# A change to a kernel

A Trainium2 kernel in Tile. Each change is traced through the code before it is run; then its result is given, and at the end why.

## The inputs

From the reference program:

~~~python
D_MODEL = 1024
BATCH = 1
SEQ = 512
DEPTH = 1
CHUNK = 64
N_META = 16
Q_BLOCK = 128
N_PAD = Q_BLOCK - N_META
PREFIX = N_PAD + N_META
MIX_WIDTH = D_MODEL
RET_HEADS = 4
RET_DV = (MIX_WIDTH // 2) // RET_HEADS
RET_DK = RET_DV // 2
FOX_HEADS = 8
FOX_DH = (MIX_WIDTH // 2) // FOX_HEADS
D_FF = 2816
CONV_W = 3
ROPE_BASE = 10000.0
EPS = 1e-6
NEG = -1e30
RET_QK = RET_HEADS * RET_DK
RET_V = RET_HEADS * RET_DV
FOX_W = FOX_HEADS * FOX_DH
SPLIT_POINTS = (RET_QK, 2 * RET_QK, 2 * RET_QK + RET_V, 2 * RET_QK + 2 * RET_V,
                2 * RET_QK + 2 * RET_V + FOX_W, 2 * RET_QK + 2 * RET_V + 2 * FOX_W,
                2 * RET_QK + 2 * RET_V + 3 * FOX_W)
IN_WIDTH = 2 * RET_QK + 2 * RET_V + 3 * FOX_W + FOX_HEADS
GRID_W = 64
CTX_LEN = 256
N_HEADS = 16
Q_RANK = 256
KV_RANK = 128
NOPE_DIM = 64
ROPE_DIM = 32
V_DIM = 64
ROPE_THETA = 10000.0
ATTN_SCALE = (NOPE_DIM + ROPE_DIM) ** -0.5
CONV_CH = D_MODEL
CONV_WIDTH = 31
CONV_HALF = CONV_WIDTH // 2
def setup_inputs(seed=0):
    out = dict(first_inputs(seed))
    for name, value in second_inputs(seed + 1).items():
        if name != "x":
            out[name + "_2"] = value
    return out
def setup_inputs(seed=0):
    import zlib
    import numpy as np
    out = dict(_drawn_inputs(seed))
    spreads = {}
    factors = {'ret_norm_g': 3.005,
     'conv_b': 2.776,
     'ctx_2': 3.897,
     'norm1_g_2': 6.185,
     'q_norm_g_2': 8.0,
     'kv_norm_g_2': 8.0,
     'conv_b_2': 42.561,
     'conv_ln_g_2': 27.794,
     'conv_ln_b_2': 51.421,
     'final_g_2': 8.187,
     'norm2_g_2': 4.949}
    for name, (base, spread) in spreads.items():
        noise = np.random.default_rng([zlib.crc32(name.encode()), seed]).standard_normal(out[name].shape)
        drawn = base * np.exp(spread * noise) if base else spread * noise
        out[name] = __import__('jax').numpy.asarray(drawn.astype(out[name].dtype))
    for name, factor in factors.items():
        out[name] = (out[name] * factor).astype(out[name].dtype)
    return out
~~~

## The kernel

This version passes the check below. Parts that the changes do not touch are left out, as marked.

~~~python
from contextlib import ExitStack
import numpy as np
import concourse.bass as bass
import concourse.tile as tile
from concourse import mybir
F32 = mybir.dt.float32
F32R = mybir.dt.float32r
BF16 = mybir.dt.bfloat16
F16 = mybir.dt.float16
I32 = mybir.dt.int32
U32 = mybir.dt.uint32
AF = mybir.ActivationFunctionType
ALU = mybir.AluOpType
AX = mybir.AxisListType
P = 128
D = 1024
KT = 8
SEQ = 512
NM = 16
NT = SEQ + NM
H1 = NT // 2
C0 = 12
NF = NT - C0
H2 = NF // 2
NCV = 15
EPS = 1e-6
NFF = 22
def f(ap):
    return ap.bitcast(F32)
class Kern:
    def __init__(self, ctx, tc, a, out):
        self.ctx, self.tc, self.nc, self.a, self.out = ctx, tc, tc.nc, a, out
        self.n = 0
        self.bg = []
        self.ssacc = {}
        self.pre = []
    def t(self, pool, shape, dt, tag, bufs=1):
        self.n += 1
        return pool.tile(shape, dt, tag=tag, name=f"{tag}_{self.n}", bufs=bufs)
    def setup(self):
        nc = self.nc
        ctx, tc = self.ctx, self.tc
        self.cp = ctx.enter_context(tc.tile_pool(name="cp", bufs=1))
        self.wp = ctx.enter_context(tc.tile_pool(name="wp", bufs=1))
        self.gp = ctx.enter_context(tc.tile_pool(name="gp", bufs=1))
        self.ident = self.const("ident", "c_ident")
        self.ones = self.t(self.cp, [P, P], F32, "ones")
        nc.vector.memset(self.ones, 1.0)
        self.zero = self.t(self.cp, [P, 8], F32, "zero")
        nc.vector.memset(self.zero, 0.0)
    def psum(self, stack, name, **tags):
        self.pp = stack.enter_context(self.tc.tile_pool(name=name, bufs=1, space=bass.MemoryType.PSUM))
        self.ptags = tags
    def pt(self, tag):
        banks, bufs = self.ptags[tag]
        return self.t(self.pp, [P, 512] if banks == 1 else [P, banks, 512], F32, "ps" + tag, bufs=bufs)
    def const(self, tag, name):
        src = self.a[name]
        t = self.t(self.cp, list(src.shape), src.dtype, tag)
        self.nc.sync.dma_start(t, src)
        return t
    def sub(self, eng, dst, x, hi):
        if eng == "pool":
            self.nc.gpsimd.tensor_tensor(dst, x, f(hi), op=ALU.subtract)
        else:
            self.nc.vector.tensor_tensor(dst, x, f(hi), op=ALU.subtract)
    def split(self, src, hi, lo, hi_eng="act", lo_eng="dve"):
        nc = self.nc
        if hi_eng == "act":
            nc.scalar.activation(hi, src, AF.Copy)
        else:
            nc.vector.tensor_copy(hi, src)
        self.sub(lo_eng, lo, src, hi)
    def prefetch(self, src, lo_eng="dve"):
        self.pre.append((src.tensor.name, src.offset, self.load_w(src, lo_eng, pre=True)))
    def load_w(self, src, lo_eng="dve", pre=False):
        if self.pre and not pre:
            name, off, w = self.pre.pop(0)
            assert (name, off) == (src.tensor.name, src.offset)
            return w
        n = 1
        for s in src.shape[1:]:
            n *= s
        assert n <= 1024
        raw = self.t(self.wp, [P, 1024], F32, "wraw", bufs=3)
        hi = self.t(self.wp, [P, 1024], F32R, "whi", bufs=2)
        lo = self.t(self.wp, [P, 1024], F32R, "wlo", bufs=2)
        shp = list(src.shape[1:])
        def v(t):
            t = t[:, :n]
            if len(shp) == 2:
                t = t.rearrange("p (a b) -> p a b", b=shp[1])
            return t
        self.nc.sync.dma_start(v(raw), src)
        self.split(raw[:, :n], hi[:, :n], lo[:, :n], lo_eng=lo_eng)
        return v(hi), v(lo)
    def mm3(self, outs, wh, wl, xh, xl, first, last):
        nc = self.nc
        for o, c in outs:
            nc.tensor.matmul(o, wh, xh[:, c], start=first, stop=False)
        for o, c in outs:
            nc.tensor.matmul(o, wh, xl[:, c], start=False, stop=False)
        for o, c in outs:
            nc.tensor.matmul(o, wl, xh[:, c], start=False, stop=last)
    def lin(self, outs, w, xh, xl, ks=None, first=True, last=True):
        wh, wl = w
        ks = ks if ks is not None else [(k, k) for k in range(wh.shape[1])]
        for i, (kw, kx) in enumerate(ks):
            self.mm3(outs, wh[:, kw], wl[:, kw], xh[:, kx], xl[:, kx],
                     first and i == 0, last and i == len(ks) - 1)
    def warm(self, fn):
        t = self.t(self.cp, [P, 1], F32, "warm")
        self.nc.scalar.activation(t, self.ones[:, :1], fn)
    def offs(self, n):
        m = 1 if n <= 512 else 2
        h = n // m
        o = [0] if h <= P else sorted(set(list(range(0, h - P + 1, P)) + [h - P]))
        return [(b, h * b, x, min(h, P)) for b in range(m) for x in o]
    def newton(self, pool, v, dst):
        nc = self.nc
        nc.scalar.activation(dst, v, AF.Sqrt)
        nc.vector.reciprocal(dst, dst)
        u = self.t(pool, [P, 8], F32, "nwu", bufs=2)[:v.shape[0], :v.shape[1]]
        nc.vector.tensor_tensor(u, v, dst, op=ALU.mult)
        nc.vector.scalar_tensor_tensor(u, u, -0.5, dst, op0=ALU.mult, op1=ALU.mult)
        nc.vector.scalar_tensor_tensor(dst, u, 1.5, dst, op0=ALU.add, op1=ALU.mult)
    def bank(self, pt, b):
        return pt[:, b] if len(pt.shape) == 3 else pt
    def ss_mm(self, ss, sq, first, last):
        o = self.offs(sq.shape[-1])
        rows, nb = o[0][3], len(o)
        c = self.bank(ss, 0)[:rows]
        if first:
            self.nc.tensor.matmul(c[:, :nb], self.ones[:, :rows], self.zero[:, :nb], start=True, stop=False)
        for i, (_, h, x, m) in enumerate(o):
            self.nc.tensor.matmul(c[:, i:i + 1], sq[:, h + x:h + x + m], self.ones[:, 0:1], start=False, stop=False)
        if last:
            self.nc.tensor.matmul(c[:, :nb], self.ones[:, :rows], self.zero[:, :nb], start=False, stop=True)
    def rstd_cols(self, ss, n, scale, pool):
        o = self.offs(n)
        v = self.t(pool, [P, 8], F32, "nwv", bufs=2)[:o[0][3], :len(o)]
        y = self.t(pool, [P, 8], F32, "nwy", bufs=2)[:o[0][3], :len(o)]
        self.nc.vector.tensor_scalar(v, self.bank(ss, 0)[:o[0][3], :len(o)], scale, EPS, op0=ALU.mult, op1=ALU.add)
        self.newton(pool, v, y)
        return y
    def row(self, dst, ps, y, n):
        nc = self.nc
        for i, (b, h, x, m) in enumerate(self.offs(n)):
            nc.tensor.matmul(self.bank(ps, b)[:, x:x + m], y[:, i:i + 1].to_broadcast([m, P]), self.ident[:m, :m],
                             start=True, stop=True)
        if n <= 512:
            nc.scalar.activation(dst, self.bank(ps, 0)[:, :n], AF.Copy)
        else:
            nc.scalar.activation(dst.rearrange("p (a b) -> p a b", a=2), ps[:, :, :n // 2], AF.Copy)
    def rstd(self, dst, ss, scale, pool):
        n = dst.shape[1]
        self.row(dst, ss, self.rstd_cols(ss, n, scale, pool), n)
    def ss_add(self, pool, ss, xk, k, n, gain=None, tag="sa", wd=NT):
        nc = self.nc
        w = xk.shape[-1]
        if k in (0, n - 1):
            sq = self.t(pool, [P, wd], F32, tag, bufs=2)[:, :w]
        else:
            sq = self.t(pool, [P, NT], F32, "nt", bufs=2)[:, :w]
        if gain is None:
            nc.scalar.activation(sq, xk, AF.Square)
        else:
            nc.scalar.activation(sq, xk, AF.Square, scale=gain)
        if k == 0:
            self.ssacc[tag] = sq
        elif k < n - 1:
            nc.vector.tensor_tensor(self.ssacc[tag], self.ssacc[tag], sq, op=ALU.add)
        if k == n - 2:
            self.ss_mm(ss, self.ssacc[tag], True, False)
        if k == n - 1:
            self.ss_mm(ss, sq, False, True)
    def norm_out(self, pool, x, rs, gain, hi, lo, bias=None, nk=KT):
        nc = self.nc
        n = x.shape[2]
        for k in range(nk):
            tmp = self.t(pool, [P, NT], F32, "nt", bufs=2)[:, :n]
            nc.vector.scalar_tensor_tensor(tmp, x[:, k], gain[:, k:k + 1], rs, op0=ALU.mult, op1=ALU.mult)
            if bias is None:
                self.split(tmp, hi[:, k], lo[:, k])
            else:
                nc.scalar.activation(hi[:, k], tmp, AF.Identity, bias=bias[:, k:k + 1])
                nc.vector.scalar_tensor_tensor(lo[:, k], tmp, bias[:, k:k + 1], f(hi[:, k]),
                                               op0=ALU.add, op1=ALU.subtract)
    def bg_run(self, n):
        for _ in range(n):
            if self.bg:
                self.bg.pop(0)()
# ... lines 193 to 201 left out
            def job(e, cb=cb, dst=dst):
                raw = self.t(self.wp, [P, 1024], F32, "wraw", bufs=3)
                nc.sync.dma_start(raw, a["w_mod"][e])
                scr = self.t(pool, [P, D], BF16, "scr")
                nc.vector.scalar_tensor_tensor(scr, raw, 1.0, cb, op0=ALU.mult, op1=ALU.mult,
                                               accum_out=dst[:, e:e + 1])
            for e in range(n):
                self.bg.append(lambda e=e, job=job: job(e))
    def block1(self):
# ... lines 211 to 220 left out
        ap = stack.enter_context(tc.tile_pool(name="attn", bufs=1))
        self.psum(stack, "psa", A=(2, 2), B=(1, 2), C=(2, 1))
        hT = self.t(self.gp, [P, KT, NT], F32, "X")
        ss = self.pt("A")
# ... lines 225 to 228 left out
        rs = self.t(ap, [P, NT], F32, "rs")
# ... lines 230 to 232 left out
        def h2(x):
            return x.rearrange("p (a b) -> p a b", a=2)
        def proj(src):
            w = self.load_w(src)
            pt = self.pt("C")
            self.lin([(pt[:, i, :H1], o2[i]) for i in range(2)], w, hh, hl)
            return pt[:, :, :H1]
# ... lines 240 to 279 left out
        ss = self.pt("C")
# ... lines 281 to 290 left out
        rs = self.t(self.cp, [P, NF], F32, "rsf")
# ... lines 292 to 296 left out
        fp = stack.enter_context(tc.tile_pool(name="ffn", bufs=1))
# ... lines 298 to 358 left out
    def ctx_load(self):
        t = self.t(self.gp, [P, KT, NT], F32, "X").rearrange("p a b -> p (a b)")
        h = self.t(self.gp, [P, KT * NT], F32R, "Z")
        def v(x, i):
            return x[:, KT * 256 * i:KT * 256 * (i + 1)].rearrange("p (a b) -> p a b", a=KT)
        cx = v(t, 0)
        self.nc.sync.dma_start(cx, self.a["ctxT"])
        return cx, v(h, 0), v(h, 1)
    def ctx_norm(self, pool, ctx):
        cx, ch, cl = ctx
        ss = self.pt("A")
        for k in range(KT):
            self.ss_add(pool, ss, cx[:, k], k, KT, tag="g")
        rs = self.t(pool, [P, 256], F32, "rc")
        self.rstd(rs, ss, 1.0 / D, pool)
        self.norm_out(pool, cx, rs, self.ac, ch, cl, bias=self.modc[:, 0:8])
    def ctx_proj(self, ctx):
        _, ch, cl = ctx
        self.ckr = self.t(self.cp, [P, 2, 256], F32, "ckr")
        for i, w in enumerate(("w2_ckv", "w2_kr")):
            pt = self.pt("A")
            self.lin([(pt[:, 0, :256], slice(0, 256))], self.load_w(self.a[w]), ch, cl)
            self.nc.scalar.activation(self.ckr[:, i], pt[:, 0, :256], AF.Copy)
# ... lines 382 to 425 left out
    def fox(self, ap, proj, h2, mh, ml, tt):
        nc, a = self.nc, self.a
        K = self
# ... lines 429 to 438 left out
            def __init__(s):
                s.qm = K.t(ap, [P, 8, 4], F32, "qm")
                s.km = K.t(ap, [P, 4, NM], F32, "km")
                nc.gpsimd.memset(s.qm, 0.0)
                s.q, s.k = {}, {}
# ... lines 444 to 463 left out
            def unit(s, p, hs, tp):
                h = 2 * p + hs
                r = slice(64 * hs, 64 * hs + 64)
                qh, ql = s.q[h]
                kh, kl = s.k[p]
                vh, vl = s.v
                nb = 2 * tp + 2
                pth = K.t(ap, [P, 4, 256], F32R, "u0", bufs=2)
                ptl = K.t(ap, [P, 4, 256], F32R, "u1", bufs=2)
                pmh = K.t(ap, [NM, 256], F32R, "pmh")
                pml = K.t(ap, [NM, 256], F32R, "pml")
                nc.gpsimd.memset(f(pth[:, nb - 1, :P]), 0.0)
                nc.gpsimd.memset(f(ptl[:, nb - 1, :P]), 0.0)
                for i2 in range(2):
                    i = 2 * tp + i2
                    c = NM + P * i
                    ns = c + P
                    sp = K.pt("A")
                    cols = [(0, 0, ns)] if ns <= 512 else [(0, 0, H1), (1, H1, H1)]
                    lg = [(sp[:, b, :w], slice(x, x + w)) for b, x, w in cols]
                    for o, x in lg:
                        nc.tensor.matmul(o, qh[:, c:c + P], kh[:, x], start=True, stop=False)
                    for o, x in lg:
                        nc.tensor.matmul(o, qh[:, c:c + P], kl[:, x], start=False, stop=False)
                    for o, x in lg:
                        nc.tensor.matmul(o, ql[:, c:c + P], kh[:, x], start=False, stop=False)
                    b, _, w = cols[-1]
                    nc.tensor.matmul(sp[:, b, w - P:w], identb, mask_b, start=False, stop=False)
                    for o, x in lg:
                        nc.tensor.matmul(o, selr[:, h:h + 1].to_broadcast([P, P]), K.cc[:, x], start=False, stop=True)
                    view = sp[:, :len(cols), :w]
                    mx = K.t(ap, [P, 1], F32, "mx", bufs=4)
                    nc.vector.tensor_reduce(mx, view, op=ALU.max, axis=AX.XY, negate=True)
                    pr = K.t(ap, [P, NT], F32, "pr", bufs=2)
                    sm = K.t(ap, [P, 1], F32, "smx", bufs=4)
                    nc.scalar.activation(pr[:, :ns].rearrange("p (a b) -> p a b", a=len(cols)), view, AF.Exp,
                                         bias=mx, accum_out=sm)
                    nc.vector.reciprocal(sm, sm)
                    nc.vector.tensor_scalar(pr[:, :ns], pr[:, :ns], sm, None, op0=ALU.mult)
                    tq = K.pt("B")
                    for j in range(i + 1):
                        cj = tt[j + 1][0]
                        nc.tensor.transpose(tq[:, j * P:j * P + P], pr[:, cj:cj + P], K.ident)
                    cs = slice(i2 * P, i2 * P + P)
                    K.split(tq[:, :(i + 1) * P].rearrange("p (a b) -> p a b", b=P), pth[:, :i + 1, cs], ptl[:, :i + 1, cs])
                    tm = K.pt("B")
                    nc.tensor.transpose(tm[:NM, :P], pr[:, :NM], K.ident)
                    K.split(tm[:NM, :P], pmh[:, cs], pml[:, cs])
                op = K.pt("B")[:, :256]
                vs = slice(P * p, P * p + P)
                for n_, (x, y) in enumerate(((vh, pmh), (vh, pml), (vl, pmh))):
                    nc.tensor.matmul(op, x[:NM, 0, vs], y, start=n_ == 0, stop=False)
                for j in range(nb):
                    for n_, (x, y) in enumerate(((vh, pth), (vh, ptl), (vl, pth))):
                        nc.tensor.matmul(op, x[:, j + 1, vs], y[:, j], start=False, stop=j == nb - 1 and n_ == 2)
                c = slice(4 + 256 * tp, 260 + 256 * tp)
                K.split(op[r], mh[r, 4 + p, c], ml[r, 4 + p, c])
            def meta(s):
                K.fox_meta(ap, s.qm, s.km, s.v[0], s.v[1], mh, ml)
# ... lines 523 to 537 left out
        cp = self.pt("B")
# ... lines 539 to 550 left out
        pt = self.t(ap, [P, 4], F32, "ptm")
# ... lines 552 to 564 left out
    def retention(self, ap, proj, vproj, h2, g_ret, mh, ml, tt):
# ... lines 566 to 576 left out
            nc.vector.tensor_tensor(h2(r1), x1, h2(cs["cq"]), op=ALU.mult)
# ... lines 578 to 582 left out
            nc.vector.tensor_tensor(h2(t2), x2, h2(cs["cq"]), op=ALU.mult)
# ... lines 584 to 587 left out
        sgm = self.t(ap, [P, 4, 4], F32, "sgm")
        def finish(o, n, sg, h):
            sq = self.t(ap, [P, 512], F32, "nt", bufs=2)[:, :n]
            nc.scalar.activation(sq, o, AF.Square)
            ss = self.pt("B")
            self.ss_mm(ss, sq, True, True)
            rs = self.t(ap, [P, 512], F32, "rs")[:, :n]
            self.rstd(rs, ss, 1.0 / P, ap)
            return rs
        def head(h):
# ... lines 598 to 629 left out
            for j in (0, 2, 3, 4, 1):
                cj, nj = tt[j]
                if j == 0:
                    pieces = [(0, C0, 4), (1, NM, 512)]
                else:
                    q0 = min(cj, NT - 256)
                    pieces = [(1, q0, NT - q0)]
                for b, q0, n in pieces:
                    sp = self.pt("B")[:nj, :n]
                    nc.tensor.matmul(sp, kst[:, cj:cj + nj], qhi[:, q0:q0 + n], start=True, stop=False)
                    nc.tensor.matmul(sp, kst[:, cj:cj + nj], qlo[:, q0:q0 + n], start=False, stop=True)
                    sd = self.t(ap, [P, 1024], F32, "u0", bufs=2)[:, :512]
                    if j == 0:
                        dd = dm[:, 0:4] if b == 0 else dm[:, 4:]
                    else:
                        d0 = P - (cj - q0)
                        dd = dt_[:, d0:d0 + n]
# ... lines 647 to 649 left out
                    sh = sh[:, :512]
                    self.split(sd[:nj, :n], sh[:nj, :n], sl[:nj, :n], lo_eng="pool")
                    o = op[:, 0, :4] if b == 0 else op[:, 1, q0 - NM:]
                    for n_, (x, y) in enumerate(((rvh, sh), (rvh, sl), (rvl, sh))):
                        nc.tensor.matmul(o, x[:nj, j, vs], y[:nj, :n], start=j == 0 and n_ == 0,
                                         stop=(j == 1 or b == 0) and n_ == 2)
            nc.scalar.activation(om[:, h], op[:, 0, :4], AF.Copy)
            prg = proj(a["w_rg"][h])
            sg = self.t(ap, [P, NT], F32, "pr", bufs=2)
            nc.scalar.activation(h2(sg), prg, AF.Silu)
            nc.gpsimd.tensor_copy(sgm[:, h], sg[:, C0:NM])
            o = op[:, 1]
            rs = finish(o, 512, None, h)
            nc.vector.scalar_tensor_tensor(rs, rs, g_ret[:, h:h + 1], sg[:, NM:], op0=ALU.mult, op1=ALU.mult)
            mx = self.t(ap, [P, 512], F32, "nt", bufs=2)
            nc.vector.tensor_tensor(mx, o, rs, op=ALU.mult)
            self.split(mx, mh[:, h, 4:], ml[:, h, 4:])
        return head
    def block2(self, res, r1, r2):
        nc, a, tc = self.nc, self.a, self.tc
        x = res[:, :, 4:NF]
        qg = self.const("qg", "q_norm_g")
        kg = self.const("kg", "kv_norm_g")
        cb = self.const("cb2", "conv_b_2")
        lng = self.const("lng", "conv_ln_g")
        lnb = self.const("lnb", "conv_ln_b")
        mod, modc = self.mod, self.modc
        inner = ExitStack()
        bi = inner.enter_context(tc.tile_pool(name="bi", bufs=1))
        self.psum(inner, "psb", A=(2, 2), B=(1, 2), C=(1, 1), F=(1, 1))
        cw = self.t(bi, [P, KT, 31], F32, "cw2")
        nc.sync.dma_start(cw, a["conv_w_2"])
        hh = self.t(self.gp, [P, KT, NT], F32R, "X")[:, :, :SEQ]
        hl = self.t(self.gp, [P, KT, NT], F32R, "Z")[:, :, :SEQ]
        KC = SEQ + 256
        kb = [self.t(bi, [P, 4, KC], F32R, f"kb{i}") for i in range(2)]
        pt0 = self.t(bi, [P, 12, 256], F32R, "pt0")
        self.norm_out(bi, x, r2, self.a1, hh, hl, bias=mod[:, 0:8])
        xs = self.xs_dram
        nc.scalar.dma_start(xs, x)
        yt = self.t(self.gp, [P, KT * NT], F32R, "Y")
        zs = self.zs_dram
        pts = [(pt0[:, :6], pt0[:, 6:]), (yt[:, 0:1536].rearrange("p (a b) -> p a b", a=6), yt[:, 1536:3072].rearrange("p (a b) -> p a b", a=6))]
        lat = slice(0, SEQ)
        def proj(src):
            w = self.load_w(src)
            pt = self.pt("A")
            self.lin([(pt[:, 0], lat)], w, hh, hl)
            return pt[:, 0]
        pl = proj(a["w2_ckv"])
        pc = self.ckr[:, 0]
        sq = self.t(bi, [P, KC], F32, "pr", bufs=3)
        nc.scalar.activation(sq[:, lat], pl, AF.Square)
        nc.scalar.activation(sq[:, SEQ:], pc, AF.Square)
        ss = self.pt("A")
        self.ss_mm(ss, sq, True, True)
        rs = self.t(bi, [P, KC], F32, "pr", bufs=3)
        self.rstd(rs, ss, 1.0 / P, bi)
        ckv = self.t(bi, [P, KC], F32, "ckv")
        nc.vector.scalar_tensor_tensor(ckv[:, lat], pl, kg[:, 0:1], rs[:, lat], op0=ALU.mult, op1=ALU.mult)
        nc.vector.scalar_tensor_tensor(ckv[:, SEQ:], pc, kg[:, 0:1], rs[:, SEQ:], op0=ALU.mult, op1=ALU.mult)
        ckh = self.t(bi, [P, KC], F32R, "ckh")
        ckl = self.t(bi, [P, KC], F32R, "ckl")
        self.split(ckv, ckh, ckl)
        c4 = self.t(bi, [P, SEQ], F32, "qh", bufs=2)
        nc.sync.dma_start(c4, a["c_c4"])
        s4 = self.t(bi, [P, SEQ], F32, "ql", bufs=2)
        nc.sync.dma_start(s4, a["c_s4"])
        pt = proj(a["w2_kr"])
        pt2 = proj(a["w2_krs"])
# ... lines 720 to 725 left out
        for i in range(2):
            for x_, r in ((0, slice(64, 128)), (1, slice(0, 64))):
                self.split(kr[r], kb[i][r, 2 * x_], kb[i][r, 2 * x_ + 1])
        cq = self.t(bi, [P, 2, SEQ], F32, "cq")
        ss = self.pt("B")
        for e in range(2):
            pt = proj(a["w2_cq"][e])
            nc.vector.tensor_copy(cq[:, e], pt)
            self.ss_add(bi, ss, cq[:, e], e, 2, tag="y", wd=SEQ + 30)
        rs = self.t(bi, [P, SEQ], F32, "rs")
        self.rstd(rs, ss, 1.0 / 256, bi)
        cqh = self.t(bi, [P, 2, SEQ], F32R, "cqh")
        cql = self.t(bi, [P, 2, SEQ], F32R, "cql")
        for e in range(2):
            nc.vector.scalar_tensor_tensor(cq[:, e], cq[:, e], qg[:, e:e + 1], rs, op0=ALU.mult, op1=ALU.mult)
            self.split(cq[:, e], cqh[:, e], cql[:, e])
        cse = [self.t(bi, [P, SEQ], F32, f"cs{x}") for x in range(2)]
        for x_ in range(2):
            nc.sync.dma_start(cse[x_], a["c_cs"][:, x_])
        taps = []
        def conv_g(ct):
            w = self.load_w(a["w2_conv"][8 + ct])
            pg = self.pt("F")
            self.lin([(pg, lat)], w, hh, hl)
            y = self.t(bi, [P, SEQ + 30], F32, "y", bufs=2)
            nc.gpsimd.memset(y[:, :15], 0.0)
            nc.gpsimd.memset(y[:, 15 + SEQ:], 0.0)
            nc.scalar.activation(y[:, 15:15 + SEQ], pg, AF.Sigmoid)
            ys[ct] = y
        def conv_a(ct):
            w = self.load_w(a["w2_conv"][ct])
            pa = self.pt("F")
            self.lin([(pa, lat)], w, hh, hl)
            y = ys[ct]
            nc.vector.tensor_tensor(y[:, 15:15 + SEQ], pa, y[:, 15:15 + SEQ], op=ALU.mult)
            zc = self.t(bi, [P, SEQ], F32, "z", bufs=2)
            zp = self.t(bi, [P, 2, SEQ], F32, "zp")
            def tap(i):
                for j in range(2 * i, min(2 * i + 2, NCV)):
                    if j == 0:
                        nc.vector.tensor_scalar(zc, y[:, :SEQ], cw[:, ct, 0:1], cb[:, ct:ct + 1], op0=ALU.mult, op1=ALU.add)
                    else:
                        nc.vector.scalar_tensor_tensor(zc, y[:, j:j + SEQ], cw[:, ct, j:j + 1], zc, op0=ALU.mult, op1=ALU.add)
                for j in range(NCV + 2 * i, min(NCV + 2 * i + 2, 31)):
                    zj = zp[:, 0] if j == NCV else zp[:, 1]
                    nc.gpsimd.tensor_tensor(zj, y[:, j:j + SEQ], cw[:, ct, j:j + 1].to_broadcast([P, SEQ]), op=ALU.mult)
                    if j > NCV:
                        nc.gpsimd.tensor_tensor(zp[:, 0], zp[:, 0], zj, op=ALU.add)
                if i == 7:
                    nc.gpsimd.tensor_tensor(zc, zc, zp[:, 0], op=ALU.add)
                    nc.gpsimd.dma_start(zs[:, ct], zc)
            for i in range(8):
                taps.append(lambda i=i: tap(i))
        def small_w(src, n, tag):
            raw = self.t(bi, [P, n], F32, tag + "r")
            nc.sync.dma_start(raw.rearrange("p (a b) -> p a b", b=src.shape[-1]) if len(src.shape) == 3 else raw, src)
            hi = self.t(bi, [P, n], F32R, tag + "h")
            lo = self.t(bi, [P, n], F32R, tag + "l")
            self.split(raw, hi, lo)
            return hi, lo
        vt = [self.t(bi, [P, 6, P], F32R, f"v{i}") for i in range(2)]
        qs = {}
        def prep_k(p):
            wkh, wkl = small_w(a["w2_uk"][p], P, "wk")
            pk = self.pt("A")
            o = [(pk[:, i, :384], slice(384 * i, 384 * i + 384)) for i in range(2)]
            self.mm3(o, wkh, wkl, ckh, ckl, True, True)
            for hs in range(2):
                r = slice(64 * hs, 64 * hs + 64)
                v = [kb[p % 2][r, 2 * hs + y].rearrange("p (a b) -> p a b", a=2) for y in range(2)]
                self.split(pk[r, :, :384], v[0], v[1])
        def prep(h):
            p, hs = h // 2, h % 2
            r = slice(64 * hs, 64 * hs + 64)
            wqh, wql = small_w(a["w2_uq"][h], 256, "wq")
            pq = self.pt("C")
            for e in range(2):
                self.mm3([(pq, lat)], wqh[:, e * P:e * P + P], wql[:, e * P:e * P + P],
                         cqh[:, e], cql[:, e], e == 0, e == 1)
            qf = self.t(bi, [P, NT], F32, "nt", bufs=2)[:, :SEQ]
            nc.vector.tensor_tensor(qf, pq, cse[hs], op=ALU.mult)
            qh = self.t(bi, [P, SEQ], F32R, "qh", bufs=2)
            ql = self.t(bi, [P, SEQ], F32R, "ql", bufs=2)
            self.split(qf, qh, ql)
            qs[h] = (qh, ql)
            if hs == 0:
                prep_k(p)
            wv = self.t(bi, [P, 64], F32, "wv", bufs=2)
            nc.sync.dma_start(wv, a["w2_uv"][p][:, r])
            pv = self.pt("C")
            for s_ in range(6):
                nc.tensor.matmul(pv[:, s_ * 64:s_ * 64 + 64], ckv[:, s_ * P:s_ * P + P], wv, start=True, stop=True)
            self.split(pv[:, :384].rearrange("p (a b) -> p a b", a=6), vt[hs][:, :, :64], vt[hs][:, :, 64:])
        def unit(h, qq):
            p, hs = h // 2, h % 2
            r = slice(64 * hs, 64 * hs + 64)
            qh, ql = qs[h]
            v = vt[hs]
            kh, kl = kb[p % 2][:, 2 * hs], kb[p % 2][:, 2 * hs + 1]
            pth, ptl = pts[qq]
            for i2 in range(2):
                c = (2 * qq + i2) * P
                sp = self.pt("A")
                o = [(sp[:, b, :384], slice(384 * b, 384 * b + 384)) for b in range(2)]
                self.mm3(o, qh[:, c:c + P], ql[:, c:c + P], kh, kl, True, True)
                view = sp[:, :, :384]
                mx = self.t(bi, [P, 1], F32, "mx", bufs=4)
                nc.vector.tensor_reduce(mx, view, op=ALU.max, axis=AX.XY, negate=True)
                pr = self.t(bi, [P, KC], F32, "pr", bufs=3)
                sm = self.t(bi, [P, 1], F32, "smx", bufs=4)
                nc.scalar.activation(pr.rearrange("p (a b) -> p a b", a=2), view, AF.Exp, bias=mx, accum_out=sm)
                nc.vector.reciprocal(sm, sm)
                nc.vector.tensor_scalar(pr, pr, sm, None, op0=ALU.mult)
                cs_ = slice(i2 * P, i2 * P + P)
                for b in range(2):
                    tp = self.pt("B")[:, :384]
                    for j in range(3):
                        nc.tensor.transpose(tp[:, j * P:j * P + P], pr[:, (3 * b + j) * P:(3 * b + j + 1) * P],
                                            self.ident)
                    jj = slice(3 * b, 3 * b + 3)
                    self.split(tp.rearrange("p (a b) -> p a b", a=3), pth[:, jj, cs_], ptl[:, jj, cs_])
                fill(1, i2)
            op = self.pt("C")[:, :256]
            for s_ in range(6):
                nc.tensor.matmul(op, v[:, s_], pth[:, s_], start=s_ == 0, stop=s_ == 5)
                if s_ < 5:
                    nc.tensor.matmul(op[:64], v[:, s_, :64], ptl[:, s_], start=False, stop=False)
                if s_ == 0:
                    nc.tensor.matmul(op[:64], v[:, 5, :64], ptl[:, 5], start=False, stop=False)
            cq_ = slice(256 * qq, 256 * qq + 256)
            rc = self.t(bi, [P, 256], F32, "rc", bufs=2)
            nc.scalar.activation(rc[r], op[64:], AF.Copy)
            nc.vector.tensor_tensor(rc[r], op[:64], rc[r], op=ALU.add)
            nc.sync.dma_start(self.ao_dram[r, p, cq_], rc[r])
        def gate(e):
            w = self.load_w(a["w2_gate"][e], lo_eng="pool")
            pg = self.pt("F")
            self.lin([(pg, lat)], w, hh, hl)
            sg = self.t(bi, [P, NT], F32, "nt", bufs=2)[:, :SEQ]
            nc.scalar.activation(sg, pg, AF.Copy)
            nc.scalar.dma_start(self.sg_dram[:, e], sg)
        ys = {}
        jobs = []
        for ct in range(8):
            jobs += [lambda ct=ct: conv_g(ct), lambda ct=ct: conv_a(ct), lambda ct=ct: gate(2 * ct),
                     lambda ct=ct: gate(2 * ct + 1)]
        def fill(nt, nj):
            for q, n in ((taps, nt), (jobs, nj)):
                for _ in range(n):
                    if q:
                        q.pop(0)()
        prep(0)
        fill(0, 2)
        for h in range(16):
            unit(h, 0)
            if h + 1 < 16:
                prep(h + 1)
            unit(h, 1)
        fill(99, 99)
        inner.close()
        self.prefetch(a["w2_omla"][0])
        bc = inner.enter_context(tc.tile_pool(name="bc", bufs=1))
        self.psum(inner, "psc", A=(1, 6), B=(1, 2))
        ma = self.t(bc, [P, KT, SEQ], F32, "ma")
        z = self.t(self.gp, [P, KT, NT], F32, "Y")[:, :, :SEQ]
        nc.gpsimd.dma_start(z, zs)
        ss = self.pt("B")
        for k in range(KT):
            nc.tensor.matmul(ss, self.ones, z[:, k], start=k == 0, stop=k == KT - 1)
        aoh = self.t(self.gp, [P, KT, NT], F32R, "X")[:, :, :SEQ]
        aol = self.t(self.gp, [P, KT, NT], F32R, "Z")[:, :, :SEQ]
        for k in range(KT):
            xe = self.t(bc, [P, SEQ], F32, "xe", bufs=3)
            nc.sync.dma_start(xe, self.ao_dram[:, k])
            self.split(xe, aoh[:, k], aol[:, k])
        mu = self.t(bc, [P, SEQ], F32, "mu")
        nc.scalar.activation(mu, ss, AF.Copy, scale=1.0 / D)
        ss = self.pt("B")
        for k in range(KT):
            nc.vector.tensor_tensor(z[:, k], z[:, k], mu, op=ALU.subtract)
            self.ss_add(bc, ss, z[:, k], k, KT)
        rs = self.t(bc, [P, SEQ], F32, "rs")
        self.rstd(rs, ss, 1.0 / D, bc)
        yh = self.t(bc, [P, KT, SEQ], F32R, "yh")
        yl = self.t(bc, [P, KT, SEQ], F32R, "yl")
        for k in range(KT):
            tmp = self.t(bc, [P, NT], F32, "nt", bufs=2)[:, :SEQ]
            nc.vector.tensor_tensor(tmp, z[:, k], rs, op=ALU.mult)
            nc.scalar.activation(tmp, tmp, AF.Silu, scale=lng[:, k:k + 1], bias=lnb[:, k:k + 1])
            self.split(tmp, yh[:, k], yl[:, k], lo_eng="pool")
        def gated(g, e, w_, parts):
            sg = self.t(bc, [P, SEQ], F32, "sg", bufs=2)
            nc.sync.dma_start(sg, self.sg_dram[:, 8 * g + e])
            nc.scalar.activation(sg, sg, AF.Sigmoid)
            w = self.load_w(a[w_][e])
            py = self.pt("A")
            for i, (xh, xl) in enumerate(parts):
                n = xh.shape[1]
                self.lin([(py, lat)], w, xh, xl, ks=[(n * i + k, k) for k in range(n)], first=i == 0,
                         last=i == len(parts) - 1)
            return py, sg
        for e in range(KT):
            py, sg = gated(0, e, "w2_omla", [(aoh, aol)])
            nc.vector.tensor_tensor(ma[:, e], py, sg, op=ALU.mult)
        mh = self.t(bc, [P, KT, SEQ], F32R, "mh")
        ml = self.t(bc, [P, KT, SEQ], F32R, "ml")
        self.warm(AF.Sqrt)
        for e in range(KT):
            py, sg = gated(1, e, "w2_pw", [(yh, yl)])
            m = self.t(bc, [P, SEQ], F32, "m", bufs=2)
            nc.vector.tensor_tensor(m, py, sg, op=ALU.mult)
            nc.vector.tensor_tensor(m, m, ma[:, e], op=ALU.add)
            self.split(m, mh[:, e], ml[:, e])
        ss = self.pt("B")
        x2 = self.t(self.gp, [P, KT, NT], F32, "Y")[:, :, :SEQ]
        for e in range(KT):
            w = self.load_w(a["w2_out"][e])
            xe = self.t(bc, [P, SEQ], F32, "xe", bufs=3)
            nc.sync.dma_start(xe, xs[:, e])
            nc.vector.scalar_tensor_tensor(xe, xe, self.g_fin[:, e:e + 1], r1, op0=ALU.mult, op1=ALU.mult)
            pt = self.pt("A")
            self.lin([(pt, lat)], w, mh, ml)
            nc.vector.scalar_tensor_tensor(x2[:, e], pt, mod[:, 16 + e:17 + e], xe, op0=ALU.mult, op1=ALU.add)
            self.ss_add(bc, ss, x2[:, e], e, KT)
        self.prefetch(a["w2_pq"][0])
        self.prefetch(a["w2_pq"][1])
        rs = self.t(self.cp, [P, NF], F32, "rsg")[:, :SEQ]
        self.rstd(rs, ss, 1.0 / D, bc)
        inner.close()
        return x2, rs
    def dump(self, h, l, pool):
        nc = self.nc
        for k in range(KT):
            t = self.t(pool, [P, SEQ], F32, "dump", bufs=2)
            nc.vector.tensor_tensor(t, f(h[:, k]), f(l[:, k]), op=ALU.add)
            nc.sync.dma_start(self.out[:, k * SEQ:(k + 1) * SEQ], t)
    def route(self, pa, h2h, h2l, gd, fill):
        nc, a = self.nc, self.a
        lat = slice(0, SEQ)
        TG = 8
        TB = 64
        iob = self.t(pa, [P, 16], F32, "io16")
        nc.gpsimd.dma_start(iob, a["c_iota16"])
        iof = self.t(pa, [P, P], F32, "iof")
        nc.gpsimd.dma_start(iof, a["c_iota"])
        ior = self.t(pa, [P, P, TG], F16, "ior")
        nc.gpsimd.tensor_copy(ior, iof[:, :, None].to_broadcast([P, P, TG]))
        best = self.t(pa, [P, 4, 8, 16], F32, "best")
        ee = [self.t(pa, [P, 4, 8, 16], F32, f"e{x}") for x in range(2)]
        def top16(src, n, v, ix, tag):
            s2 = self.t(pa, [P, n], F32, tag, bufs=2)
            nc.vector.max(v[:, 0:8], src)
            nc.vector.max_index(ix[:, 0:8], v[:, 0:8], src)
            nc.vector.match_replace(s2, v[:, 0:8], src, -3.0e38)
            nc.vector.max(v[:, 8:16], s2)
            nc.vector.max_index(ix[:, 8:16], v[:, 8:16], s2)
        for h in range(8):
            tv, tif = [], []
            for p in range(2):
                w = self.load_w(a["w2_pq"][2 * h + p], lo_eng="pool")
                sk = self.t(pa, [P, P], F32, "sk", bufs=2)
                nc.sync.dma_start(sk, a["sub_keys"][2 * h + p])
                pt = self.pt("Q")
                self.lin([(pt, lat)], w, h2h, h2l)
# ... lines 990 to 1049 left out
        for tb in range(SEQ // TB):
            gs = self.t(pa, [P, P * TB], F32, "gs", bufs=2).rearrange("p (a b) -> p a b", b=TB)
            for tg in range(0, TB, TG):
                c = slice(tb * TB + tg, tb * TB + tg + TG)
                def bc(x):
                    return x[:, None, c].to_broadcast([P, P, TG])
                if tg % 32 == 0:
# ... lines 1057 to 1076 left out
    def peer(self, x, rs):
# ... lines 1078 to 1080 left out
        gd = nc.dram_tensor("g_dram", [8, P, P, 64], F32, kind="Internal").ap()
        sd = nc.dram_tensor("s_dram", [P, P, SEQ], F32, kind="Internal").ap()
        NSP = self.nsp
        stack = ExitStack()
        pa = stack.enter_context(tc.tile_pool(name="pa", bufs=1))
# ... lines 1086 to 1088 left out
        self.norm_out(pa, x, rs, self.a2, h2h, h2l, bias=self.mod[:, 24:32])
# ... lines 1090 to 1093 left out
        def ucol(pool, j):
            w = self.load_w(a["w2_u"][j], lo_eng="pool" if j < NSP else "dve")
            pt = self.pt("U")
            self.lin([(pt, lat)], w, h2h, h2l)
            s = self.t(pool, [P, SEQ], F32, "s", bufs=2)
            nc.scalar.activation(s, pt, AF.Gelu)
            return s
        todo = list(range(NSP))
        def fill(n):
            for _ in range(n):
                if todo:
                    j = todo.pop(0)
                    nc.scalar.dma_start(sd[j], ucol(pa, j))
# ... lines 1107 to 1110 left out
        pb = stack.enter_context(tc.tile_pool(name="pb", bufs=1))
        self.psum(stack, "pse", U=(1, 3), V=(1, 4), N=(1, 1))
        acc = self.t(pb, [P, KT, SEQ], F32, "acc")
        GJ = 4
        ss = self.pt("N")
# ... lines 1116 to 1149 left out
        rs = self.t(pb, [P, SEQ], F32, "rs")
# ... lines 1151 to 1155 left out
def wtile(w, m=P):
    k, e = w.shape
    return np.ascontiguousarray(w.reshape(k // P, P, e // m, m).transpose(2, 1, 0, 3))
def wcols(w):
    k, e = w.shape
    return np.ascontiguousarray(w.reshape(k // P, P, e).transpose(1, 0, 2))
def cols(v):
    return np.ascontiguousarray(v.reshape(-1, P).T)
def consts():
# ... lines 1165 to 1181 left out
    c["c_rep"] = np.tile(np.eye(NM, dtype=np.float32), (1, 8))
# ... lines 1183 to 1190 left out
    ang = np.tile(ang, (4, 1))
# ... lines 1192 to 1203 left out
def consts2():
# ... lines 1205 to 1210 left out
    ss = np.concatenate([-np.sin(ar), np.sin(ar), -np.sin(ac), np.sin(ac)], 1).T.astype(np.float32)
    c["c_c4"] = np.tile(cc, (4, 1))
    c["c_s4"] = np.tile(ss, (4, 1))
# ... lines 1214 to 1217 left out
def prep2(x, o):
# ... lines 1219 to 1236 left out
    o["w2_kr"] = wcols(np.tile(kr, (1, 4)))
    o["w2_krs"] = wcols(np.tile(kr[:, swap], (1, 4)))
    o["w2_cq"] = wtile(w[:, :256])
    o["w2_conv"] = wtile(w[:, 416:416 + 2048])
    o["w2_gate"] = wtile(w[:, 416 + 2048:])
    uq = x["w_uq_2"][0].reshape(256, 16, 96)
    nope, rope = uq[:, :, :64], uq[:, :, 64:]
# ... lines 1244 to 1249 left out
    o["w2_uv"] = np.ascontiguousarray(ukv[:, :, :, 64:].reshape(P, 8, P).transpose(1, 0, 2))
    o["w2_omla"] = wtile(x["w_o_mla_2"][0])
    o["w2_pw"] = wtile(x["w_pw_2"][0])
    o["w2_out"] = wtile(x["w_out_2"][0])
    o["w2_pq"] = wtile(x["w_pq_2"][0])
# ... lines 1255 to 1262 left out
def prep(x):
    x = {k: np.asarray(v) for k, v in x.items()}
    o = consts()
    h = np.concatenate([x["meta_tokens"], x["x"][0]], 0)
    o["hT"] = np.ascontiguousarray(h.T.reshape(KT, P, NT).transpose(1, 0, 2))
    o["attn_norm_g"] = cols(x["attn_norm_g"][0])
    o["ret_norm_g"] = cols(x["ret_norm_g"][0])
    o["ffn_norm_g"] = cols(x["ffn_norm_g"][0])
    o["final_norm_g"] = cols(x["final_norm_g"])
    o["fox_forget_b"] = np.ascontiguousarray(x["fox_forget_b"].reshape(8, 1))
    o["conv_w"] = np.ascontiguousarray(x["conv_w"][0].reshape(3, NFF, P).transpose(2, 1, 0))
    o["conv_b"] = cols(x["conv_b"][0])
    w = x["w_in"][0]
    rq, rk, rv, rg, fq, fk, fv, ff = np.split(w, [256, 512, 1024, 1536, 2048, 2560, 3072], axis=1)
    def halves(m):
        return np.ascontiguousarray(m.reshape(D, 4, 2, 32).transpose(0, 2, 1, 3).reshape(D, 256))
    o["w_rq"] = wtile(halves(rq))
    o["w_rk"] = wtile(halves(rk))
    o["w_rv"] = wcols(rv)
    o["w_rg"] = wtile(rg)
    o["w_fq"] = wtile(fq)
    o["w_fk"] = wtile(fk)
    o["w_fv"] = wcols(fv)
    o["w_ff"] = wcols(ff)
    o["w_out"] = wtile(x["w_out"][0])
    o["w_up"] = wtile(x["w_up"][0])
    o["w_down"] = wtile(x["w_down"][0])
    prep2(x, o)
    return o
def program(tc, a, out, dbg=None):
    with ExitStack() as ctx:
        k = Kern(ctx, tc, a, out)
        k.dbg = dbg
        k.setup()
        k.xs_dram = tc.nc.dram_tensor("xs_dram", [P, KT, SEQ], F32, kind="Internal").ap()
        k.sg_dram = tc.nc.dram_tensor("sg_dram", [P, 16, SEQ], F32, kind="Internal").ap()
        k.ao_dram = tc.nc.dram_tensor("ao_dram", [P, KT, SEQ], F32, kind="Internal").ap()
        k.zs_dram = tc.nc.dram_tensor("zs_dram", [P, KT, SEQ], F32, kind="Internal").ap()
        r = k.block1()
        if dbg == "mid":
            res, r1, r2 = r
            x = res[:, :, 4:NF]
            for kk in range(KT):
                tc.nc.vector.scalar_tensor_tensor(x[:, kk], x[:, kk], k.g_fin[:, kk:kk + 1], r1, op0=ALU.mult, op1=ALU.mult)
            tc.nc.sync.dma_start(out.rearrange("p (a b) -> p a b", a=KT), x)
            return
        r = k.block2(*r)
        if dbg == "attn":
            return
        k.nsp = 40
        k.peer(*r)
def kernel(**inputs):
# ... lines 1315 to 1318 left out
    aps = {k: nc.dram_tensor(k, v.shape, mybir.dt.from_np(v.dtype), kind="ExternalInput").ap()
           for k, v in arrays.items()}
    out = nc.dram_tensor("out_0_dram", [P, KT * SEQ], F32, kind="ExternalOutput").ap()
# ... lines 1322 to 1327 left out
~~~

## The check

Each version is built for the chip and then run in the instruction-level simulator with its race detector on. The run must end, and the outputs must be finite and agree with the reference within bounds. A version can fail by a data race, a semaphore race, a deadlock, NaN or inf, wrong values, a read of memory that it has not written, or a refusal by the build. The simulator fills memory that was never written with NaN and refuses most reads of bytes that still belong to an earlier tile. Tile gives a tile its slot at its first write; tiles of one tag take their slots in the order in which the code first writes them, while other ready work may be reordered; a deadlock over slots is found when the kernel is built. The race detector takes semaphore waits and drains, with what follows from them, as order. Queue order serves between TensorE's matmuls and transposes, except in the row-tile case below; on another engine it does not order a compute instruction's write after an earlier compute instruction's read, whatever the distance. It also counts as data races, when nothing orders them, two engines on one PSUM bank and 32-partition quadrant, reads included; two matmuls from different row tiles of one tiling mode into one bank and quadrant; and two Pool instructions in which different Q7 cores both read or both write the same 16 partitions, the cores being counted from each operand's start partition. A wait on an engine's compute instruction covers its earlier compute instructions. Most reads of SBUF or PSUM bytes last written under another tensor's name are refused, padding included.

## Change 1, to the kernel above

~~~diff
--- before.py
+++ after.py
@@ -23,6 +23,7 @@
 NF = NT - C0
 H2 = NF // 2
 NCV = 15
+NGA = 3
 EPS = 1e-6
 NFF = 22
 def f(ap):
@@ -773,6 +774,10 @@
                         nc.gpsimd.tensor_tensor(zp[:, 0], zp[:, 0], zj, op=ALU.add)
                 if i == 7:
                     nc.gpsimd.tensor_tensor(zc, zc, zp[:, 0], op=ALU.add)
+                    if ct == 0:
+                        nc.gpsimd.tensor_copy(zsum, zc)
+                    else:
+                        nc.gpsimd.tensor_tensor(zsum, zsum, zc, op=ALU.add)
                     nc.gpsimd.dma_start(zs[:, ct], zc)
             for i in range(8):
                 taps.append(lambda i=i: tap(i))
@@ -865,10 +870,12 @@
             nc.scalar.activation(sg, pg, AF.Copy)
             nc.scalar.dma_start(self.sg_dram[:, e], sg)
         ys = {}
+        zsum = self.t(self.cp, [P, NF], F32, "rsg")[:, :SEQ]
         jobs = []
         for ct in range(8):
-            jobs += [lambda ct=ct: conv_g(ct), lambda ct=ct: conv_a(ct), lambda ct=ct: gate(2 * ct),
-                     lambda ct=ct: gate(2 * ct + 1)]
+            jobs += [lambda ct=ct: conv_g(ct), lambda ct=ct: conv_a(ct)]
+            jobs += [lambda: gate(gates.pop(0)), (lambda: gate(gates.pop(0))) if ct < NGA else (lambda: None)]
+        gates = list(range(16))
         def fill(nt, nj):
             for q, n in ((taps, nt), (jobs, nj)):
                 for _ in range(n):
@@ -876,6 +883,7 @@
                         q.pop(0)()
         prep(0)
         fill(0, 2)
+        fill(4, 2)
         for h in range(16):
             unit(h, 0)
             if h + 1 < 16:
@@ -883,21 +891,13 @@
             unit(h, 1)
         fill(99, 99)
         inner.close()
-        self.prefetch(a["w2_omla"][0])
         bc = inner.enter_context(tc.tile_pool(name="bc", bufs=1))
         self.psum(inner, "psc", A=(1, 6), B=(1, 2))
         ma = self.t(bc, [P, KT, SEQ], F32, "ma")
         z = self.t(self.gp, [P, KT, NT], F32, "Y")[:, :, :SEQ]
         nc.gpsimd.dma_start(z, zs)
         ss = self.pt("B")
-        for k in range(KT):
-            nc.tensor.matmul(ss, self.ones, z[:, k], start=k == 0, stop=k == KT - 1)
-        aoh = self.t(self.gp, [P, KT, NT], F32R, "X")[:, :, :SEQ]
-        aol = self.t(self.gp, [P, KT, NT], F32R, "Z")[:, :, :SEQ]
-        for k in range(KT):
-            xe = self.t(bc, [P, SEQ], F32, "xe", bufs=3)
-            nc.sync.dma_start(xe, self.ao_dram[:, k])
-            self.split(xe, aoh[:, k], aol[:, k])
+        nc.tensor.matmul(ss, self.ones, zsum, start=True, stop=True)
         mu = self.t(bc, [P, SEQ], F32, "mu")
         nc.scalar.activation(mu, ss, AF.Copy, scale=1.0 / D)
         ss = self.pt("B")
@@ -912,7 +912,7 @@
             tmp = self.t(bc, [P, NT], F32, "nt", bufs=2)[:, :SEQ]
             nc.vector.tensor_tensor(tmp, z[:, k], rs, op=ALU.mult)
             nc.scalar.activation(tmp, tmp, AF.Silu, scale=lng[:, k:k + 1], bias=lnb[:, k:k + 1])
-            self.split(tmp, yh[:, k], yl[:, k], lo_eng="pool")
+            self.split(tmp, yh[:, k], yl[:, k])
         def gated(g, e, w_, parts):
             sg = self.t(bc, [P, SEQ], F32, "sg", bufs=2)
             nc.sync.dma_start(sg, self.sg_dram[:, 8 * g + e])
@@ -925,13 +925,19 @@
                          last=i == len(parts) - 1)
             return py, sg
         for e in range(KT):
-            py, sg = gated(0, e, "w2_omla", [(aoh, aol)])
+            py, sg = gated(1, e, "w2_pw", [(yh, yl)])
             nc.vector.tensor_tensor(ma[:, e], py, sg, op=ALU.mult)
         mh = self.t(bc, [P, KT, SEQ], F32R, "mh")
         ml = self.t(bc, [P, KT, SEQ], F32R, "ml")
         self.warm(AF.Sqrt)
+        aoh = self.t(self.gp, [P, KT, NT], F32R, "X")[:, :, :SEQ]
+        aol = self.t(self.gp, [P, KT, NT], F32R, "Z")[:, :, :SEQ]
+        for k in range(0, KT, 2):
+            xe = self.t(self.wp, [P, 1024], F32, "wraw", bufs=3).rearrange("p (a b) -> p a b", a=2)
+            nc.sync.dma_start(xe, self.ao_dram[:, k:k + 2])
+            self.split(xe, aoh[:, k:k + 2], aol[:, k:k + 2])
         for e in range(KT):
-            py, sg = gated(1, e, "w2_pw", [(yh, yl)])
+            py, sg = gated(0, e, "w2_omla", [(aoh, aol)])
             m = self.t(bc, [P, SEQ], F32, "m", bufs=2)
             nc.vector.tensor_tensor(m, py, sg, op=ALU.mult)
             nc.vector.tensor_tensor(m, m, ma[:, e], op=ALU.add)
~~~

### Trace

1. The hunks in order.
   - `NGA = 3` is a new constant.
   - `tap(7)` gains a Pool copy or add into `zsum`.
   - `zsum` is a `cp` tile of tag "rsg", 512 of 516 columns used.
   - The `jobs` list now pops indices from `gates = list(range(16))`, with a second gate only for `ct < NGA`.
   - `fill(4, 2)` is added before the head loop.
   - The prefetch of `w2_omla[0]` goes, and so do the eight mean matmuls and the early `aoh`/`aol` load. One matmul on `zsum` replaces the eight.
   - The `yh`/`yl` split moves from Pool to Vector.
   - The two `gated` loops swap: `w2_pw` with sg rows 8 to 15 comes first, then `w2_omla` with rows 0 to 7.
   - `aoh`/`aol` (tags X, Z) are loaded between the loops through "wraw", two k at a time.

2. Does the running sum hold all eight channel tiles? `tap(7)` runs `nc.gpsimd.tensor_tensor(zc, zc, zp[:, 0], op=ALU.add)`, then for ct 0 `tensor_copy(zsum, zc)`, and for ct 1 to 7 `tensor_tensor(zsum, zsum, zc)`. The first touch is a full write of [128, 512], so nothing unwritten is read. Operands are SBUF fp32, all from partition 0, so each Q7 core stays on its own 16 partitions. Tile orders the dependent accesses. After the last tap, `matmul(ss, self.ones, zsum, start=True, stop=True)` sums over partitions, giving the same 1024-channel sum as before up to rounding. The output is 512 fp32, one bank. This place closes.

3. Can the slot of "rsg" block? The tag has one buffer. The later `rs = self.t(self.cp, [P, NF], F32, "rsg")` is written after the `zsum` matmul, its last reader, so that pair is in order. An earlier user in block1 would matter: if `r1` were that tile, its read in the `w2_out` loop would come after the first write of `zsum`, and the slot would never free. If `r2` were, its last read is the opening `norm_out`, which is harmless. The printed block1 line shows only "rsf", and the lines that create `r1` and `r2` are left out, so this stays undecided and carries no verdict.

4. Does the extra `fill(4, 2)` upset the tap order? `fill(0, 2)` runs `conv_g(0)` and `conv_a(0)`, leaving 8 taps. `fill(4, 2)` runs taps 0 to 3, then jobs 2 and 3. Each unit then runs two taps and one job, taps first.
   - Unit 0 runs taps 4 and 5 and job 4, `conv_g(1)`, which takes the second "y" buffer.
   - Unit 1 runs taps 6 and 7, then job 5, `conv_a(1)`, whose `zp` has one buffer. Tap 7 of ct 0 has just been issued, so `zp` can be released.
   - Each later ct repeats with a period of four units and eight taps. `conv_a(7)`, job 29, lands in unit 25, and its taps run in units 26 to 29.

   No slot cycle arises here.

5. How many gates are issued? Each ct contributes `lambda: gate(gates.pop(0))` once and, where `ct < NGA`, once more.
   - ct 0: gates 0 and 1. ct 1: gates 2 and 3. ct 2: gates 4 and 5.
   - ct 3: gate 6, then `lambda: None`. ct 4: gate 7. ct 5: gate 8. ct 6: gate 9. ct 7: gate 10.

   The total is 8 + 3 = 11. `gates` is bound before the first `fill`, so the late lookup is sound, and the list then holds [11, 12, 13, 14, 15].

6. Is the remainder consumed elsewhere? `fill(99, 99)` empties `taps` and `jobs`, but those hold only the lambdas counted above; it never touches `gates`. After `inner.close()` the printed block2 contains no call of `gate` and no use of `gates`. The sole writer of the DRAM tensor in the printed code is `nc.scalar.dma_start(self.sg_dram[:, e], sg)` inside `gate(e)`. block2 is printed whole in this region. Columns 11 to 15 of `sg_dram`, an Internal tensor of shape [P, 16, SEQ], therefore have no writer.

7. Who reads those columns? `gated` does `nc.sync.dma_start(sg, self.sg_dram[:, 8 * g + e])`. The first loop now calls `gated(1, e, "w2_pw", ...)`:
   - e = 0, 1, 2 read columns 8, 9, 10, which are written.
   - e = 3 reads column 11, which is never written. e = 4 to 7 read 12 to 15, equally empty.

   The loaded tile then passes through `AF.Sigmoid`, multiplies `py` into `ma[:, 3]` and reaches `m`, `mh` and every `w2_out` column. With NaN in unwritten memory this cannot come out right on any schedule.

8. Remaining places: the prefetch. `self.pre` would have held `w2_omla[0]`, while the next `load_w` now asks for `w2_pw[0]`. With the prefetch removed the list is empty at that point and the name assertion is not reached. The later `w2_pq` prefetches are unchanged.

9. The moved load of attention outputs. `xe` is a "wraw" tile seen as [128, 2, 512], filled from `self.ao_dram[:, k:k + 2]`, the same shape. k = 0, 2, 4, 6 covers all eight planes. `split` uses ScalarE and VectorE on SBUF fp32 with a free-dimension step, which is legal. The X and Z slots held `hh` and `hl`, whose last readers are the projections issued before `inner.close()`. `aoh` and `aol` are filled before `gated(0, 0, ...)` reads them. "wraw" rotates in code order with no holder needing a later one, so this closes.

10. The swapped sums. `ma` now receives the conv branch and `m` the MLA branch; the addition is commutative, and gate rows still match their weights (g = 1 with `w2_pw`, g = 0 with `w2_omla`). The Vector split of `yh`/`yl` takes two SBUF inputs, both from partition 0, so the Trainium skill's hazard of two Vector inputs starting in different quadrants does not arise.

11. Weighing. The certain fault is the five missing gates: 11 of 16 columns are produced and column 11 is fetched in the fourth trip of the first gated loop. The "rsg" question is only possible and rests on unseen lines; if it held, the build would meet it earlier as a deadlock. The forecast is a failure through a read of never-written DRAM. The same bytes, being NaN, could instead be reported as NaN on the way, which is the nearest alternative.

Verdict before the run: it reads memory that it has not written, or goes out of bounds (chance of passing: 3 in 100).

### Result

The version produced NaN or inf.

~~~text
NonfiniteError: sg_dram has 65536 nan elements, 100%
~~~

## Why change 1 failed

Another version passed the same check. Against the failing version (the hunks that bear on the fault; 5 others are left out):

~~~diff
--- before.py
+++ after.py
@@ -23,7 +23,8 @@
 NF = NT - C0
 H2 = NF // 2
 NCV = 15
-NGA = 3
+NGA = 2
+NGB = 3
 EPS = 1e-6
 NFF = 22
 def f(ap):
@@ -862,9 +860,9 @@
             nc.scalar.activation(rc[r], op[64:], AF.Copy)
             nc.vector.tensor_tensor(rc[r], op[:64], rc[r], op=ALU.add)
             nc.sync.dma_start(self.ao_dram[r, p, cq_], rc[r])
-        def gate(e):
-            w = self.load_w(a["w2_gate"][e], lo_eng="pool")
-            pg = self.pt("F")
+        def gate(e, lo="pool", tag="F"):
+            w = self.load_w(a["w2_gate"][e], lo_eng=lo)
+            pg = self.pt(tag)
             self.lin([(pg, lat)], w, hh, hl)
             sg = self.t(bi, [P, NT], F32, "nt", bufs=2)[:, :SEQ]
             nc.scalar.activation(sg, pg, AF.Copy)
@@ -890,27 +888,30 @@
                 prep(h + 1)
             unit(h, 1)
         fill(99, 99)
+        while len(gates) > NGB:
+            gate(gates.pop(0), "dve", "CF"[len(gates) % 2])
+        ln = self.t(bi, [P, 2, SEQ], F32, "cq")
+        mu = ln[:, 0]
+        ss = self.pt("B")
+        nc.tensor.matmul(ss, self.ones, zsum, start=True, stop=True)
+        nc.scalar.activation(mu, ss, AF.Copy, scale=1.0 / D)
+        ss = self.pt("B")
+        for k in range(KT):
+            nc.vector.tensor_tensor(z[:, k], z[:, k], mu, op=ALU.subtract)
+            self.ss_add(bi, ss, z[:, k], k, KT, tag="y", wd=SEQ + 30)
+        rsz = self.t(self.cp, [P, NF], F32, "rsg")[:, :SEQ]
+        self.rstd(rsz, ss, 1.0 / D, bi)
+        while gates:
+            gate(gates.pop(0), "dve", "CF"[len(gates) % 2])
         inner.close()
         bc = inner.enter_context(tc.tile_pool(name="bc", bufs=1))
         self.psum(inner, "psc", A=(1, 6), B=(1, 2))
         ma = self.t(bc, [P, KT, SEQ], F32, "ma")
-        z = self.t(self.gp, [P, KT, NT], F32, "Y")[:, :, :SEQ]
-        nc.gpsimd.dma_start(z, zs)
-        ss = self.pt("B")
-        nc.tensor.matmul(ss, self.ones, zsum, start=True, stop=True)
-        mu = self.t(bc, [P, SEQ], F32, "mu")
-        nc.scalar.activation(mu, ss, AF.Copy, scale=1.0 / D)
-        ss = self.pt("B")
-        for k in range(KT):
-            nc.vector.tensor_tensor(z[:, k], z[:, k], mu, op=ALU.subtract)
-            self.ss_add(bc, ss, z[:, k], k, KT)
-        rs = self.t(bc, [P, SEQ], F32, "rs")
-        self.rstd(rs, ss, 1.0 / D, bc)
         yh = self.t(bc, [P, KT, SEQ], F32R, "yh")
         yl = self.t(bc, [P, KT, SEQ], F32R, "yl")
         for k in range(KT):
             tmp = self.t(bc, [P, NT], F32, "nt", bufs=2)[:, :SEQ]
-            nc.vector.tensor_tensor(tmp, z[:, k], rs, op=ALU.mult)
+            nc.vector.tensor_tensor(tmp, z[:, k], rsz, op=ALU.mult)
             nc.scalar.activation(tmp, tmp, AF.Silu, scale=lng[:, k:k + 1], bias=lnb[:, k:k + 1])
             self.split(tmp, yh[:, k], yl[:, k])
         def gated(g, e, w_, parts):
~~~

The message reports NaN in `sg_dram`. The only writer is `nc.scalar.dma_start(self.sg_dram[:, e], sg)` inside `gate(e)`. The change issues one gate per `ct` and a second only for `ct < NGA`, so 8 + 3 = 11 gates run and indices 11 to 15 stay in `gates`. `fill(99, 99)` drains `taps` and `jobs`, never `gates`. `gated(1, e, "w2_pw", ...)` then loads `self.sg_dram[:, 8 * g + e]`. Trips 0 to 2 read columns 8 to 10, which are written, and trip 3 reads column 11, which is not.

One column is 128 × 512 = 65536 elements, the count in the message, all NaN by the simulator's fill. Column 11 is likely the one; the message names none.

The repair sets `NGA = 2`, giving 8 + 2 = 10 gates. `while len(gates) > NGB:` adds three and `while gates:` the last three, 16 in all. The wider `gate` signature serves these calls. This cures the fault.

The deciding rule comes from the code and the check's stated fill: a DRAM column read without a writer. On a chip (not run) the five gate columns would still never be computed, so the load would take whatever HBM held and the output would be wrong.

The trace in hindsight. The cause was right, the kind of failure was not. Step 11 says "The forecast is a failure through a read of never-written DRAM"; the check reported NaN in `sg_dram`, which step 11 kept only as "the nearest alternative". Steps 5 to 7 decided it, and their numbers recount: 11 gates, columns 11 to 15 empty, column 11 in the fourth trip. Step 4's schedule recounts too, with `conv_a(7)` as job 29 in unit 25. 

Step 3 rested on left-out block1 lines. The run reached the simulator, so the build found no slot deadlock on "rsg". The printed hunks of the passing version read `zsum` and then put `rsz` on that tag; whether they leave the line that creates `zsum` unchanged is not shown.

To carry over. When a change turns a fixed list of jobs into pops from a queue, count the pops against the queue's length and find who drains the rest before the first read of each column. In this checker, a load from an Internal DRAM tensor that nothing wrote can surface as NaN instead of as a refused read.
